# A change to a kernel

A Trainium2 kernel in Tile for eight cores. Each change is traced through the code before it is run; then its result is given, and at the end why.

## The inputs

From the reference program:

~~~python
D_MODEL = 2048
BATCH = 1
SEQ = 256
DEPTH = 1
PLE_DIM = 256
EPS = 1e-6
SSM_EXPAND = 2
D_INNER = SSM_EXPAND * D_MODEL
SSM_HEAD_DIM = 64
SSM_HEADS = D_INNER // SSM_HEAD_DIM
SSM_GROUPS = 8
HEADS_PER_GROUP = SSM_HEADS // SSM_GROUPS
D_STATE = 128
CONV_WIDTH = 4
CHUNK = 128
CONV_DIM = D_INNER + 2 * SSM_GROUPS * D_STATE
D_POOL = D_MODEL
POOL_WINDOWS = (2, 4, 8, 16)
POOL_GROUPS = len(POOL_WINDOWS)
POOL_GROUP_DIM = D_POOL // POOL_GROUPS
D_FF = ((8 * D_MODEL // 3 + 255) // 256) * 256
IN_PROJ_DIM = D_INNER + CONV_DIM + SSM_HEADS + D_POOL + 2 * D_MODEL
kernel_name = "hybrid_ssd_pool_gated_block"
_drawn_inputs = setup_float32
def setup_float32(seed: int = 0) -> dict:
    key = jax.random.key(0)
    ks = jax.random.split(key, 24)
    f32 = jnp.float32
    def nrm(k, shape, scale):
        return jax.random.normal(k, shape, f32) * scale
    def gain(k, shape):
        return 1.0 + 0.1 * jax.random.normal(k, shape, f32)
    dt0 = jnp.exp(jax.random.uniform(ks[5], (DEPTH, SSM_HEADS), f32, math.log(1e-3), math.log(1e-1)))
    dt_bias = dt0 + jnp.log(-jnp.expm1(-dt0))
    a_log = jnp.log(jax.random.uniform(ks[6], (DEPTH, SSM_HEADS), f32, 1.0, 16.0))
    return {
        "x": nrm(ks[0], (BATCH, SEQ, D_MODEL), 1.0),
        "p": nrm(ks[1], (DEPTH, BATCH, SEQ, PLE_DIM), 1.0),
        "w_in": nrm(ks[2], (DEPTH, D_MODEL, IN_PROJ_DIM), D_MODEL ** -0.5),
        "conv_w": nrm(ks[3], (DEPTH, CONV_WIDTH, CONV_DIM), CONV_WIDTH ** -0.5),
        "conv_b": nrm(ks[4], (DEPTH, CONV_DIM), 0.02),
        "dt_bias": dt_bias,
        "a_log": a_log,
        "d_skip": gain(ks[7], (DEPTH, SSM_HEADS)),
        "ssm_norm_g": gain(ks[8], (DEPTH, D_INNER)),
        "w_ssm_out": nrm(ks[9], (DEPTH, D_INNER, D_MODEL), D_INNER ** -0.5),
        "w_pool_grp": nrm(ks[10], (DEPTH, POOL_GROUPS, POOL_GROUP_DIM, POOL_GROUP_DIM), POOL_GROUP_DIM ** -0.5),
        "pool_scale": gain(ks[11], (DEPTH, D_POOL)),
        "w_pool_out": nrm(ks[12], (DEPTH, D_POOL, D_MODEL), D_POOL ** -0.5),
        "w_mix_out": nrm(ks[13], (DEPTH, D_MODEL, D_MODEL), D_MODEL ** -0.5),
        "g_pre_mix": gain(ks[14], (DEPTH, D_MODEL)),
        "g_post_mix": gain(ks[15], (DEPTH, D_MODEL)),
        "g_pre_ffn": gain(ks[16], (DEPTH, D_MODEL)),
        "g_post_ffn": gain(ks[17], (DEPTH, D_MODEL)),
        "w_ffn_in": nrm(ks[18], (DEPTH, D_MODEL, 2 * D_FF), D_MODEL ** -0.5),
        "w_ffn_out": nrm(ks[19], (DEPTH, D_FF, D_MODEL), D_FF ** -0.5),
        "w_ple_proj": nrm(ks[20], (DEPTH, PLE_DIM, D_MODEL), PLE_DIM ** -0.5),
        "w_ple_gate": nrm(ks[21], (DEPTH, D_MODEL, D_MODEL), D_MODEL ** -0.5),
    }
def setup_float32(seed=0):
    import zlib
    import numpy as np
    out = dict(_drawn_inputs(seed))
    spreads = {}
    factors = {'conv_b': 3.431}
    for name, (base, spread) in spreads.items():
        noise = np.random.default_rng([zlib.crc32(name.encode()), seed]).standard_normal(out[name].shape)
        drawn = base * np.exp(spread * noise) if base else spread * noise
        out[name] = __import__('jax').numpy.asarray(drawn.astype(out[name].dtype))
    for name, factor in factors.items():
        out[name] = (out[name] * factor).astype(out[name].dtype)
    return out
def setup_inputs():
    return {k: jnp.asarray(v).astype(jnp.bfloat16) for k, v in setup_float32(0).items()}
~~~

## The kernel

This version passes the check below. Parts that the changes do not touch are left out, as marked.

~~~python
import ml_dtypes
import numpy as np
import concourse.bass as bass
from concourse import mybir
from concourse.kernels.custom_comms.operand import DstId, remote_transfer
from concourse.libnrt import PhysicalAddress, get_dma_mask_from_physical, logical_to_physical_core_id
BF = mybir.dt.bfloat16
F32 = mybir.dt.float32
ALU = mybir.AluOpType
ACT = mybir.ActivationFunctionType
ENG = mybir.EngineType
PAIR_ENGINES = 8
GROUPS = [list(range(8))]
EPS = 1e-6
NEG = -1.0e30
def input_shard_spec():
    m = ("core_a", "core_b", "hbm")
    return {
        "w_ssm_out": (None, None, m),
        "w_pool_out": (None, None, m),
        "w_mix_out": (None, m, None),
        "w_ffn_out": (None, m, None),
        "w_ple_gate": (None, None, m),
        "w_ple_proj": (None, None, m),
    }
def pool_matrices():
    t = np.arange(256)[None, :]
    s = np.arange(256)[:, None]
    ms = []
    for w in (2, 4, 8, 16):
        m = ((s <= t) & (s > t - w)) / np.minimum(t + 1, w).astype(np.float64)
        m = m - (s == t)
        ms.append(m)
    return np.stack(ms).astype(np.float32).astype(ml_dtypes.bfloat16)
def kernel(tc, ins, outs):
    nc = tc.nc
# ... lines 37 to 39 left out
    with (
        tc.sbuf_pool(name="cst", bufs=1) as cst,
        tc.sbuf_pool(name="wts", bufs=1) as wts,
        tc.sbuf_pool(name="act", bufs=1) as act,
# ... lines 44 to 46 left out
    ):
        rA = act.tile([128, 4096], BF, name="rA")
        rB = act.tile([128, 4096], BF, name="rB")
        rC = act.tile([128, 8192], BF, name="rC")
        W = act.tile([128, 16 * 1408], BF, name="W")
        xt = W[:, 12544:16640].rearrange("p (a n) -> p a n", a=2)
        gpr = act.tile([16, 128], BF, name="gpr")
# ... lines 54 to 58 left out
        with tc.collective(replica_groups=GROUPS, shared_outs=shared, sems=21) as cc:
            body(tc, nc, ins, out, ds, cst, wts, act, tmp, psa, rA, rB, rC, W, xt, gpr, pid, cc)
def body(tc, nc, ins, out, ds, cst, wts, act, tmp, psa, rA, rB, rC, W, xt, gpr, pid, cc):
    V, A, T, G = nc.vector, nc.scalar, nc.tensor, nc.gpsimd
    A.preload_act_table_set("natural_log_exp_and_others")
    sem = iter(cc.sems)
    def xchg(dst_t, src_ap, kind):
        s = next(sem)
        pat = {"ag": dict(repeat="R p f -> S p R f"), "a2a": dict(rearrange="R p S f -> S p R f")}[kind]
        inc = cc.remote_dma_broadcast_einops(dst_t, src_ap, remote_sem=s, **pat)
        cc.wait_inc(s, inc, acquire=[dst_t])
    def pair_ag(dst, src, static_src):
        s = next(sem)
        for arm in tc.SwitchCoreId([ENG.Pool], n=128):
# ... lines 73 to 75 left out
            for to in (arm.logical, arm.logical ^ 1):
# ... lines 77 to 80 left out
                pa = PhysicalAddress.from_phys(other)
                moves.append(remote_transfer(
                    dst_ids=[DstId(rid=pa.rid, pnc=pa.pnc)], dma_engine_mask=mask, remote_sem=s.sem,
                    src=src[:] if static_src else src[:, to & 1], dst=dst[:, par]))
            cc.remote_dma_fused(moves)
        cc.wait_inc(s, 2 * PAIR_ENGINES, acquire=[dst[:]])
    def mmtile(shape, dt=F32, name="mm"):
        return psa.tile(shape, dt, name=name, tag="mm", bufs=4)
    def sptile(shape, dt=F32, name="sp"):
        return psa.tile(shape, dt, name=name, tag="sp", bufs=2)
    def cptile(shape, dt=F32, name="cp"):
        return psa.tile(shape, dt, name=name, tag="cp", bufs=2)
    def k1(shape, dt, name):
        return tmp.tile(shape, dt, name=name, tag="k1", bufs=7)
    def k2(shape, dt, name):
        return tmp.tile(shape, dt, name=name, tag="k2", bufs=7)
    def k4(shape, dt, name):
        return tmp.tile(shape, dt, name=name, tag="k4", bufs=3)
    def region(t, i, n):
        return t[:, i * 8 * n:(i + 1) * 8 * n].rearrange("p (r f) -> p r f", r=8)
    pall = W[:, 18304:22400].rearrange("p (r f) -> p r f", r=8)
    bc = rA[:, 0:512].rearrange("p (s f) -> p s f", s=2)
    pl4 = rA[:, 512:1536].rearrange("p (s f) -> p s f", s=2)
    yall = [region(rC, h, 512) for h in range(2)]
    rm = [region(rA, h, 256) for h in range(2)]
    ha = [region(rB, h, 256) for h in range(2)]
    idf = cst.tile([128, 128], F32, name="idf")
    idb = cst.tile([128, 128], BF, name="idb")
    oneb = cst.tile([128, 128], BF, name="oneb")
    onef = cst.tile([128, 128], F32, name="onef")
    msk = cst.tile([128, 128], BF, name="msk")
    sel = cst.tile([72, 8, 128], BF, name="sel")
    epst = cst.tile([128, 1], F32, name="epst")
    V.memset(oneb[:], 1.0)
    V.memset(epst[:], EPS)
    V.memset(onef[:], 1.0)
    G.affine_select(idb[:], oneb[:], pattern=[[-1, 128]], compare_op=ALU.is_equal, fill=0.0,
                    base=0, channel_multiplier=1)
    G.affine_select(idf[:], onef[:], pattern=[[-1, 128]], compare_op=ALU.is_equal, fill=0.0,
                    base=0, channel_multiplier=1)
    pidg = G.partition_id()
    prm = act.tile([14, 128], BF, name="prm")
    prn = act.tile([54, 128], BF, name="prn")
    hp = act.tile([128, 3, 8], BF, name="hp")
    cw = ins["conv_w"][0]
    cb_ = ins["conv_b"][0]
    for i, nm in enumerate(("dt_bias", "a_log", "d_skip")):
        G.dma_start(out=hp[:, i, :], in_=ins[nm][0][ds(pidg * 8, 8)].partition_broadcast(128))
    def prow(r0, n, src):
        G.dma_start(out=prn[r0:r0 + n, :], in_=src)
    prow(0, 4, ins["ssm_norm_g"][0][ds(pidg * 512, 512)].rearrange("(c p) -> c p", p=128))
    prow(4, 2, ins["pool_scale"][0][ds(pidg * 256, 256)].rearrange("(c p) -> c p", p=128))
    for i, nm in enumerate(("g_post_mix", "g_pre_ffn", "g_post_ffn")):
        prow(6 + 16 * i, 16, ins[nm][0].rearrange("(c p) -> c p", p=128))
    spl = act.tile([72, 256], BF, name="spl")
    V.memset(spl[:], 0.0)
    one8 = act.tile([8, 256], F32, name="one8")
    V.memset(one8[:], 1.0)
# ... lines 139 to 141 left out
    def load_in(name, base, width, tag=None):
        t = wts.tile([128, 16, width], BF, name=name, tag=tag or name)
        step = min(width, 256)
        for i in range(0, width, step):
            sync.dma_start(out=t[:, :, i:i + step], in_=w_in[:, :, ds(pid * width + (base + i), step)])
        return t
    par = pid % 2
    bc0 = par * 1024 + (pid // 2) * 256
    w_bc = wts.tile([128, 16, 256], BF, name="w_bc")
    def load_bc(k):
        sync.dma_start(out=w_bc[:, 4 * k:4 * k + 4], in_=w_in[:, 4 * k:4 * k + 4, ds(bc0 + 8192, 256)])
# ... lines 153 to 158 left out
    w_u = wts.tile([128, 16, 264], BF, name="w_u")
    sync.dma_start(out=w_u[:, :, 256:264], in_=w_in[:, :, ds(pid * 8 + 10240, 8)])
    cwx = act.tile([4, 512], BF, name="cwx")
    w_x = wts.tile([128, 16, 512], BF, name="w_x")
# ... lines 163 to 176 left out
    m_sb = cst.tile([128, 2, 256], BF, name="m_sb")
# ... lines 178 to 182 left out
    SYNC = mybir.DependencyInfo(mybir.DependencyClass.Sync, mybir.DependencyReason.DATA)
    def pace_after(ld, name):
        tc.add_manual_dep(ld.ins, name, SYNC, reason="pace")
    def paced(dst, src, room=3.2):
        ld = sync.dma_start(out=dst, in_=src)
        us = 2 * dst.size() / 330e3
        left = room - us
        for nm, u in reversed(chain):
            if left < u:
                pace_after(ld, nm)
                break
            left -= u
        chain.append((ld.ins.name, us))
        return ld
    def paced_in(dst, col, width):
        for k in range(0, 16, 4):
            paced(dst[:, k:k + 4], w_in[:, k:k + 4, ds(col, width)])
    w_f = W[:].rearrange("p (c n) -> p c n", c=16)
    fv = ins["w_ffn_in"][0].rearrange("(c p) n -> p c n", p=128)
    def load_f(cuts, after=None):
        for lo, hi in zip(cuts, cuts[1:]):
            ks = slice(lo, hi)
            ld = paced(w_f[:, ks, 0:704], fv[:, ks, ds(pid * 704, 704)])
            if after:
                pace_after(ld, after)
            paced(w_f[:, ks, 768:1408], fv[:, ks, ds(pid * 704 + 5632, 640)])
    def load_tails():
        for lo, hi in ((0, 8), (8, 16)):
            paced(w_f[:, lo:hi, 704:768], fv[:, lo:hi, ds(pid * 704 + 5632 + 640, 64)])
    fo = ins["w_ffn_out"][0]
    w_o1 = wts.tile([128, 4, 2048], BF, name="w_o1", tag="w_z")
    w_o2 = wts.tile([128, 2, 2048], BF, name="w_o2", tag="w_gs")
    w_pg = wts.tile([128, 16, 256], BF, name="w_pg", tag="w_gp")
    def load_fo(after):
        for i in range(1, 4):
            ld = paced(w_o1[:, i], fo[128 * i:128 * i + 128, :])
            if i == 1:
                pace_after(ld, after)
        paced(w_o2[:, 0], fo[512:640, :])
        paced(w_o2[0:64, 1], fo[640:704, :])
        V.memset(w_o2[64:128, 1], 0.0)
    def load_pg():
        pgv = ins["w_ple_gate"][0].rearrange("(c p) n -> p c n", p=128)
        for i in range(2):
            paced(w_pg[:, 8 * i:8 * i + 8], pgv[:, 8 * i:8 * i + 8])
    parts = ((0, 0, 8), (0, 8, 8), (1, 0, 10), (1, 10, 6))
    def rsq(dst, src, scale, lname):
        l = tmp.tile(list(dst.shape), F32, name=lname)
        A.activation(l[:], src, ACT.Ln, scale=scale, bias=epst[:])
        A.activation(dst, l[:], ACT.Exp, scale=-0.5)
    def sigmoid(e, src):
        A.activation(e, src, ACT.Exp, scale=-1.0)
        A.activation(e, e, ACT.Ln, bias=1.0)
        A.activation(e, e, ACT.Exp, scale=-1.0)
    def mul(dst, a, b):
        V.tensor_tensor(dst, a, b, ALU.mult)
    wm = sptile([128, 128], name="wm")
    def keep_warm(n, w):
        for i in range(n):
            T.matmul(w[:], lhsT=oneb[:], rhs=oneb[:], start=True, stop=True)
    keep_warm(23, wm)
    g_pre = act.tile([128, 16], F32, name="g_pre")
    ss = act.tile([128, 2], F32, name="ss")
    sst = act.tile([128, 2], F32, name="sst")
    rx = act.tile([128, 2], F32, name="rx")
# ... lines 248 to 253 left out
    def x_t(a, ks):
        for k in ks:
            T.transpose(tps[a][k // 4][:, k % 4], xt[:, a, k * 128:(k + 1) * 128], idb[:])
    def x_e(a, g4, eng):
        tk = slice(128 * a, 128 * a + 128)
        cs = slice(4 * g4, 4 * g4 + 4)
        if eng:
            V.tensor_tensor(raw[:, cs, tk], tps[a][g4][:], g_pre[:, cs].unsqueeze(2).to_broadcast([128, 4, 128]),
                            ALU.mult)
        else:
            for c in range(4):
                k = 4 * g4 + c
                A.activation(raw[:, k, tk], tps[a][g4][:, c], ACT.Copy, scale=g_pre[:, k:k + 1])
    def x_r(a):
        rsq(rx[:, a:a + 1], sst[:, a:a + 1], 1.0 / 2048, f"lx{a}")
    def x_dg(a):
        V.tensor_scalar(dgr[:, a], idf[:], rx[:, a:a + 1], None, op0=ALU.mult)
    def x_bc(a):
        rps = sptile([128, 128], name="rps")
        T.matmul(rps[:], lhsT=onef[:], rhs=dgr[:, a], start=True, stop=True)
        A.copy(rbc[:, 128 * a:128 * a + 128], rps[:])
    def x_g(a, e, lo, hi):
        tk = slice(128 * a, 128 * a + 128)
        e.tensor_tensor(gx[:, lo:hi, tk], raw[:, lo:hi, tk],
                        rbc[:, tk].unsqueeze(1).to_broadcast([128, hi - lo, 128]), ALU.mult)
# ... lines 279 to 290 left out
    def proj(ps, w, c0, toks=None, ks=range(16)):
        for k in ks:
            if toks is None:
                T.matmul(ps, lhsT=w[:, k, c0:c0 + 128], rhs=gx[:, k], start=k == 0, stop=k == 15)
            else:
                tk = slice(128 * toks, 128 * toks + 128)
                T.matmul(ps[:, tk], lhsT=w[:, k, c0:c0 + 128], rhs=gx[:, k, tk], start=k == 0, stop=k == 15)
    cv = act.tile([128, 4, 256], BF, name="cv")
    cvb = act.tile([128, 2, 256], BF, name="cvb")
    accs = {}
    def conv_w(i, q, k):
        return pc[:, 8 * i + 4 * q + k:8 * i + 4 * q + k + 1]
    def conv_id(i, ps):
        accs[i] = k2([128, 2, 256], F32, "acc")
        for q in range(2):
            A.activation(accs[i][:, q], ps[:, q], ACT.Identity, scale=conv_w(i, q, 3),
                         bias=pc[:, 24 + 2 * i + q:25 + 2 * i + q])
    def conv_taps(i, ps, q):
        for s in (1, 2, 3):
            V.scalar_tensor_tensor(accs[i][:, q, s:256], ps[:, q, 0:256 - s], conv_w(i, q, 3 - s),
                                   accs[i][:, q, s:256], op0=ALU.mult, op1=ALU.add)
    def conv(i, ps):
        conv_id(i, ps)
        for q in range(2):
            conv_taps(i, ps, q)
    def conv_silu(i):
        e = k2([128, 2, 256], F32, "ce")
        A.activation(e[:], accs[i][:], ACT.Tanh)
        V.scalar_tensor_tensor(cv[:, 2 * i:2 * i + 2] if i < 2 else cvb[:], e[:], 1.0, accs[i][:],
                               op0=ALU.add, op1=ALU.mult)
    pb = mmtile([128, 2, 256], name="pb")
    ups = [mmtile([128, 264], name="ups") for _ in range(2)]
    ut = k1([128, 2, 256], BF, "ut")
    def u_proj(a, ks):
        for k in ks:
            T.matmul(ups[a][:], lhsT=raw[:, k, a * 128:(a + 1) * 128], rhs=w_u[:, k], start=k == 0, stop=k == 15)
    def pb_mm(a, ks):
        tk = slice(128 * a, 128 * a + 128)
        for k in ks:
            for q in range(2):
                T.matmul(pb[:, q, tk], lhsT=w_bc[:, k, 128 * q:128 * q + 128], rhs=raw[:, k, tk],
                         start=k == 0 and q == 0 and a == 0, stop=k == 15, skip_group_check=True)
    pb_mm(0, range(8))
    wm = cptile([128, 128], name="wm")
    tps.append([(sptile if i < 2 else cptile)([128, 4, 128], BF, name="tp1") for i in range(4)])
    x_t(1, range(8))
    keep_warm(4, wm)
# ... lines 338 to 344 left out
    x_bc(0)
    pb_mm(0, range(8, 16))
    pb_mm(1, range(8, 16))
    A.activation(junk[:, 0], xt[:, 1, 0:1024], ACT.Square, accum_out=ss[:, 0:1])
    V.scalar_tensor_tensor(junk[:, 1], xt[:, 1, 1024:2048], 1.0, xt[:, 1, 1024:2048], op0=ALU.mult,
                           op1=ALU.mult, accum_out=ss[:, 1:2])
    x_g(0, V, 0, 6)
    V.tensor_reduce(sst[:, 1:2], ss[:], mybir.AxisListType.X, ALU.add)
    x_r(1)
    x_dg(1)
    x_g(0, V, 6, 12)
    u_proj(0, range(8))
    x_bc(1)
    for k in range(0, 12, 6):
        x_g(1, V, k, k + 6)
    G.memset(msk[:], 0.0)
    G.affine_select(msk[:], msk[:], pattern=[[1, 128]], compare_op=ALU.is_ge, fill=NEG,
                    base=0, channel_multiplier=-1)
    G.memset(sel[:], 0.0)
    def mk_sel(q):
        s_ = sel[32 * q:32 * q + 8]
        G.memset(s_, 1.0)
        G.affine_select(s_, s_, pattern=[[-1, 8], [0, 128]], compare_op=ALU.is_equal, fill=0.0,
                        base=0, channel_multiplier=1)
    mk_sel(0)
    x_g(0, G, 12, 16)
    mk_sel(1)
    x_g(1, G, 12, 16)
    mk_sel(2)
    dcol = act.tile([128, 4], F32, name="dcol")
    dg = act.tile([128, 4, 128], BF, name="dg")
    G.tensor_copy(dcol[0:64, :], hp[0:64, 2, 0::2])
    G.tensor_copy(dcol[64:128, :], hp[64:128, 2, 1::2])
    for c in range(4):
        G.tensor_scalar(dg[:, c], idb[:], dcol[:, c:c + 1], None, op0=ALU.mult)
    u_proj(1, range(8))
    pps = cptile([128, 30], BF, name="pps")
    T.transpose(pps[:, 16:30], prm[:], idb[0:14, 0:14])
    for c in range(4):
        T.transpose(pps[:, 4 * c:4 * c + 4], cwx[:, c * 128:(c + 1) * 128], idb[0:4, 0:4])
    pc = act.tile([128, 30], F32, name="pc")
    V.tensor_scalar(pc[:], pps[:], 0.5, None, op0=ALU.mult)
    pbn = k2([128, 2, 256], F32, "pbn")
    V.tensor_tensor(pbn[:], pb[:], rbc[:].unsqueeze(1).to_broadcast([128, 2, 256]), ALU.mult)
    conv_id(2, pbn)
    conv_taps(2, pbn, 0)
    u_proj(0, range(8, 16))
    u_proj(1, range(8, 16))
    ab = act.tile([128, 8], F32, name="ab")
    A.activation(ab[:], hp[:, 1, :], ACT.Exp)
    dv = act.tile([128, 2, 8], F32, name="dv")
    for a in range(2):
        V.scalar_tensor_tensor(dv[:, a], ups[a][:, 256:264], rx[:, a:a + 1], hp[:, 0, :], op0=ALU.mult, op1=ALU.add)
    for a in range(2):
        V.tensor_scalar(ut[:, a], ups[a][:, 0:256], rx[:, a:a + 1], None, op0=ALU.mult)
    da = act.tile([128, 2, 8], F32, name="da")
    A.activation(da[:], dv[:], ACT.Abs)
    A.activation(da[:], da[:], ACT.Exp, scale=-1.0)
    A.activation(da[:], da[:], ACT.Ln, bias=1.0)
    dt = act.tile([128, 2, 8], F32, name="dt")
    V.scalar_tensor_tensor(dt[:], dv[:], 0.0, da[:], op0=ALU.max, op1=ALU.add)
    dta = act.tile([128, 2, 8], F32, name="dta")
    V.scalar_tensor_tensor(dta[:], dt[:], -1.0, ab[:].unsqueeze(1).to_broadcast([128, 2, 8]), op0=ALU.mult,
                           op1=ALU.mult)
    A.preload_act_table_set("exp_and_others")
    px = [mmtile([128, 2, 256], name="pj")]
    proj(px[0][:, 0], w_x, 0)
    plp = sptile([128, 2, 256], name="plp")
    for c in range(2):
        T.matmul(plp[:, c], lhsT=ut[:, 0, c * 128:(c + 1) * 128], rhs=m_sb[:, 0], start=True, stop=False,
                 skip_group_check=True)
        T.matmul(plp[:, c, 128:256], lhsT=ut[:, 1, c * 128:(c + 1) * 128], rhs=m_sb[:, 1, 128:256],
                 start=False, stop=True, skip_group_check=True)
    pld = k1([128, 2, 256], BF, "pld")
    A.copy(pld[:], plp[:])
    ppn = cptile([128, 54], BF, name="ppn")
    T.transpose(ppn[:], prn[:], idb[0:54, 0:54])
    pn = act.tile([128, 54], F32, name="pn")
    A.activation(pn[:, 0:4], ppn[:, 0:4], ACT.Copy, scale=0.5)
    A.copy(pn[:, 4:54], ppn[:, 4:54])
    G_POST, G_FPRE, G_FPOST = (pn[:, 6 + 16 * i:22 + 16 * i] for i in range(3))
# ... lines 426 to 438 left out
    V.tensor_tensor(c2[:], c1[:], hi1[:], ALU.subtract)
    A.copy(spl[64:72], c2[:])
    conv_silu(2)
    pair_ag(bc, cvb, False)
    pair_ag(pl4, pld[:].rearrange("p c t -> p (c t)"), True)
    paced_in(w_x[:, :, 256:512], pid * 512 + 4352, 256)
    w_z = wts.tile([128, 16, 512], BF, name="w_z")
    for i in range(2):
        paced_in(w_z[:, :, 256 * i:256 * i + 256], pid * 512 + 256 * i, 256)
    w_grp = wts.tile([128, 4, 256], BF, name="w_grp")
# ... lines 449 to 453 left out
    w_gp = wts.tile([128, 16, 256], BF, name="w_gp")
    paced_in(w_gp, pid * 256 + 14400, 256)
    w_pp = wts.tile([128, 2, 256], BF, name="w_pp")
    sync.dma_start(out=w_pp[:], in_=ins["w_ple_proj"][0].rearrange("(c p) n -> p c n", p=128))
    pt = act.tile([128, 2, 256], BF, name="pt")
# ... lines 459 to 461 left out
    w_po = wts.tile([128, 16, 256], BF, name="w_po", tag="w_bc")
    pov = ins["w_pool_out"][0].rearrange("(c p) n -> p c n", p=128)
    for i in range(4):
        paced(w_po[:, 4 * i:4 * i + 4], pov[:, 4 * i:4 * i + 4])
        for r0, n, base in xrows[i:i + 1]:
            sync.dma_start(out=xm[r0:r0 + n, :], in_=x[ds(pid * n + base, n), :])
    w_gs = wts.tile([128, 16, 256], BF, name="w_gs")
    for i in range(4):
        paced(w_gs[:, 4 * i:4 * i + 4], w_in[:, 4 * i:4 * i + 4, ds(pid * 256 + 12352, 256)])
    w_so = wts.tile([128, 32, 256], BF, name="w_so", tag="w_x")
# ... lines 472 to 474 left out
    w_mx = wts.tile([128, 2, 2048], BF, name="w_mx", tag="w_u")
    mxv = ins["w_mix_out"][0].rearrange("(c p) n -> p c n", p=128)
    for i in range(4):
        cs = slice(1024 * (i % 2), 1024 * (i % 2) + 1024)
        paced(w_mx[:, i // 2, cs], mxv[:, i // 2, cs])
    load_f(range(5))
    proj(px[0][:, 1], w_x, 128)
    nps = cptile([128, 2, 8], name="nps")
    for a in range(2):
        T.transpose(nps[:, a], cum[:, a * 128:(a + 1) * 128], idf[0:8, 0:8])
    ncum = act.tile([128, 2, 8], F32, name="ncum")
    V.tensor_scalar(ncum[:], nps[:], -1.0, None, op0=ALU.mult)
    conv(0, px[0])
    dec0 = k4([128, 8, 256], BF, "dec0")
    dec1 = k2([128, 8, 128], BF, "dec1")
    def decay0(hh):
        ps = cptile([128, 2, 256], name="cum0")
        for q in range(2):
            h = 2 * hh + q
            T.matmul(ps[:, q], lhsT=sel[:, h], rhs=spl[:], start=True, stop=False, skip_group_check=True)
            T.matmul(ps[:, q, 0:128], lhsT=idb[:], rhs=msk[:], start=False, stop=True, skip_group_check=True)
        for q in range(2):
            h = 2 * hh + q
            A.activation(dec0[:, h], ps[:, q], ACT.Exp, bias=ncum[:, 0, h:h + 1])
    def decay1(hh):
        ps = cptile([128, 4, 128], name="cum1")
        for q in range(4):
            h = 4 * hh + q
            T.matmul(ps[:, q], lhsT=sel[:, h], rhs=spl[:, 128:256], start=True, stop=False)
            T.matmul(ps[:, q], lhsT=idb[:], rhs=msk[:], start=False, stop=True)
        for q in range(4):
            h = 4 * hh + q
            A.activation(dec1[:, h], ps[:, q], ACT.Exp, bias=ncum[:, 1, h:h + 1])
    px.append(mmtile([128, 2, 256], name="pj"))
    proj(px[1][:, 0], w_x, 256)
    decay0(0)
    proj(px[1][:, 1], w_x, 384)
    conv_silu(0)
    conv(1, px[1])
    decay0(1)
    sz = k2([128, 4, 256], BF, "sz")
    def zsilu(i, ps):
        e = k2([128, 2, 256], F32, "ze")
        A.activation(e[:], ps[:], ACT.Tanh, scale=0.5)
        V.scalar_tensor_tensor(sz[:, 2 * i:2 * i + 2], e[:], 1.0, ps[:], op0=ALU.add, op1=ALU.mult)
    pz = [mmtile([128, 2, 256], name="pj")]
    proj(pz[0][:, 0], w_z, 0)
    decay0(2)
    conv_silu(1)
    cbp = sptile([128, 384], name="cbp")
    T.matmul(cbp[:, 0:256], lhsT=bc[:, 0, 0:128], rhs=bc[:, 1], start=True, stop=True)
    T.matmul(cbp[:, 256:384], lhsT=bc[:, 0, 128:256], rhs=bc[:, 1, 128:256], start=True, stop=True)
    cbs = k1([128, 384], BF, "cbs")
    A.copy(cbs[:], cbp[:])
    proj(pz[0][:, 1], w_z, 128)
    decay0(3)
    V.tensor_tensor(dec0[:], dec0[:], cbs[:, 0:256].unsqueeze(1).to_broadcast([128, 8, 256]), ALU.mult)
    psrc = k1([128, 2, 256], BF, "psrc")
    pmx = sptile([128, 2, 256], name="pmx")
    for d in range(2):
        for c in range(4):
            T.matmul(pmx[:, d], lhsT=w_grp[:, c, d * 128:(d + 1) * 128],
                     rhs=pl4[:, c // 2, 256 * (c % 2):256 * (c % 2) + 256], start=c == 0, stop=c == 3)
    for d in range(2):
        A.activation(psrc[:, d], pmx[:, d], ACT.Copy, scale=pn[:, 4 + d:5 + d])
    xchg(pall, psrc[:].rearrange("p d t -> p (d t)"), "ag")
    xtp = sptile([128, 2, 512], BF, name="xtp")
    for a in range(2):
        for c in range(4):
            T.transpose(xtp[:, a, c * 128:(c + 1) * 128], cv[:, c, a * 128:(a + 1) * 128], idb[:])
    xdt = k2([128, 2, 8, 64], BF, "xdt")
    V.tensor_tensor(
        xdt[:].rearrange("p a h q -> p (a h) q"), xtp[:].rearrange("p a (h q) -> p (a h) q", q=64),
        dt[:].rearrange("p a h -> p (a h)").unsqueeze(2).to_broadcast([128, 16, 64]), ALU.mult)
    decay1(0)
    pz.append(mmtile([128, 2, 256], name="pj"))
    proj(pz[1][:, 0], w_z, 256)
    decay1(1)
    V.tensor_tensor(dec1[:], dec1[:], cbs[:, 256:384].unsqueeze(1).to_broadcast([128, 8, 128]), ALU.mult)
    zsilu(0, pz[0])
    proj(pz[1][:, 1], w_z, 384)
    zsilu(1, pz[1])
    A.preload_act_table_set("natural_log_exp_and_others")
    yps = []
    for a in range(2):
        tk = slice(128 * a, 128 * a + 128)
        ps = sptile([128, 4, 128], name="yps")
        yps.append(ps)
        for c in range(4):
            T.matmul(ps[:, c], lhsT=dg[:, c], rhs=cv[:, c, tk], start=c == 0, stop=False, skip_group_check=True)
        for c in range(4):
            for hh in range(2):
                h = 2 * c + hh
                pr = slice(64 * hh, 64 * hh + 64)
                T.matmul(ps[pr, c], lhsT=xdt[:, 0, h], rhs=dec0[:, h, tk], start=False, stop=a == 0,
                         skip_group_check=True)
                if a == 1:
                    T.matmul(ps[pr, c], lhsT=xdt[:, 1, h], rhs=dec1[:, h], start=False, stop=True,
                             skip_group_check=True)
    y2, ysq = [], []
    for a in range(2):
        t = k2([128, 4, 128], F32, "y2")
        mul(t[:], yps[a][:], sz[:, :, 128 * a:128 * a + 128])
        y2.append(t)
        q = k1([128, 4, 128], BF, "ysq")
        A.activation(q[:], t[:], ACT.Square)
        ysq.append(q)
    def ynorm(a):
        ps = cptile([128, 128], name="yss")
        for c in range(4):
            T.matmul(ps[:], lhsT=oneb[:], rhs=ysq[a][:, c], start=c == 0, stop=c == 3)
        ry = k1([128, 128], F32, "ry")
        rsq(ry[:], ps[:], 1.0 / 2048, "ly")
        ysrc = k1([128, 4, 128], BF, "ysrc")
        for c in range(4):
            V.scalar_tensor_tensor(ysrc[:, c], y2[a][:, c], pn[:, c:c + 1], ry[:], op0=ALU.mult, op1=ALU.mult)
        xchg(yall[a], ysrc[:].rearrange("p d t -> p (d t)"), "ag")
    xmp = cptile([128, 16, 32], BF, name="xmp")
    for c in range(16):
        T.transpose(xmp[:, c], xm[:, c * 128:(c + 1) * 128], idb[0:32, 0:32])
    xmt = act.tile([128, 16, 32], F32, name="xmt")
    A.copy(xmt[:], xmp[:])
    def gate(w, e, halves):
        if len(halves) == 2:
            ps, o = mmtile([128, 2, 256], name="pj"), e[:]
        else:
            ps, o = mmtile([128, 2, 128], name="pj"), e[:, :, 128 * halves[0]:128 * halves[0] + 128]
        for q in range(2):
            if len(halves) == 2:
                proj(ps[:, q], w, 128 * q)
            else:
                tk = slice(128 * halves[0], 128 * halves[0] + 128)
                for k in range(16):
                    T.matmul(ps[:, q], lhsT=w[:, k, 128 * q:128 * q + 128], rhs=gx[:, k, tk],
# ... lines 609 to 620 left out
    mg = act.tile([128, 2, 256], BF, name="mg")
    def scatter_src(nm, tn=16):
        return k4([128, 8, 16, tn], BF, nm)
    def evac_scatter(dst_, c0, ps, eng, tn=16):
        o = dst_[:].rearrange("p s c t -> p c s t")[:, c0:c0 + 4]
        i = ps[:].rearrange("p c (s t) -> p c s t", t=tn)
        return (A.copy(o, i) if eng == 0 else V.tensor_copy(o, i)).ins.name
    m1s = []
    marks = {}
    def pool_out(h):
        tk = slice(128 * h, 128 * h + 128)
        ps = mmtile([128, 2, 128], name="pop")
        pv = pall.rearrange("p r (d t) -> p r d t", t=256)
        for q in range(2):
            for k in range(16):
                T.matmul(ps[:, q], lhsT=w_po[:, k, q * 128:(q + 1) * 128], rhs=pv[:, k // 2, k % 2, tk],
                         start=k == 0, stop=k == 15)
        m1 = k1([128, 2, 128], F32, "m1")
        mul(m1[:], egp[:, :, tk], ps[:])
        m1s.append(m1)
    def ssm_mix(h, fill, points):
        fill = iter(fill)
        tk = slice(128 * h, 128 * h + 128)
        ya = yall[h].rearrange("p r (c t) -> p (r c) t", t=128)
        m2 = k1([128, 2, 128], F32, "m2")
        for q in range(2):
            ps = mmtile([128, 128], name="sop")
            for k in range(32):
                T.matmul(ps[:], lhsT=w_so[:, k, q * 128:(q + 1) * 128], rhs=ya[:, k], start=k == 0, stop=k == 31)
                if (q, k) in points:
                    next(fill, None)
            mul(m2[:, q], egs[:, q, tk], ps[:])
            for ph, t0, tn in parts:
                if ph == h:
                    sl = slice(8 * t0, 8 * t0 + 8 * tn)
                    V.tensor_tensor(mg[:, q, tk].rearrange("p (s t) -> p s t", t=16)[:, :, t0:t0 + tn],
                                    m2[:, q, sl].rearrange("p (s t) -> p s t", t=tn),
                                    m1s[h][:, q, sl].rearrange("p (s t) -> p s t", t=tn), ALU.add)
        src = scatter_src("ms")
        pms = []
        def mix_mm(c4, k):
            if k == 0:
                pms.append(mmtile([128, 4, 128], name="mxp"))
            for q in range(4):
                n = 4 * c4 + q
                T.matmul(pms[c4][:, q], lhsT=w_mx[:, k, n * 128:(n + 1) * 128], rhs=mg[:, k, tk],
                         start=q == 0 and k == 0, stop=k == 1, skip_group_check=True)
        for c4 in range(3):
            mix_mm(c4, 0)
        for c4 in range(4):
            if c4 == 3:
                mix_mm(c4, 0)
            mix_mm(c4, 1)
            mark = evac_scatter(src, 4 * c4, pms[c4], c4 % 2)
        marks["mix", h] = mark
        xchg(rm[h], src[:].rearrange("p s c t -> p s (c t)"), "a2a")
    def bt(r, tn):
        return r[:].unsqueeze(1).to_broadcast([128, 16, tn])
    def gb(g, tn):
        return g.unsqueeze(2).to_broadcast([128, 16, tn])
    def sumsq(src_ap, nm, tn):
        sq = tmp.tile([128, 16, tn], BF, name=nm + "q", tag="sq")
        A.activation(sq[:], src_ap, ACT.Square)
        return sq
    def rms(sq, nm, tn):
        ps = cptile([128, tn], name=nm + "s")
        for c in range(16):
            T.matmul(ps[:], lhsT=oneb[:], rhs=sq[:, c], start=c == 0, stop=c == 15)
        r = tmp.tile([128, tn], F32, name="rs", tag="rs")
        rsq(r[:], ps[:], 1.0 / 2048, "ls")
        return r
    def partials(recv, nm, tn):
        ps = sptile([128, 16, tn], name=nm + "p")
        for r in range(8):
            T.matmul(ps[:].rearrange("p c t -> p (c t)"), lhsT=idb[:], rhs=recv[:, r], start=r == 0, stop=r == 7)
        return ps
    x1 = []
    def mix_in(h):
        ps = partials(rm[h], f"mx{h}", 16)
        sq = sumsq(ps[:], f"mx{h}", 16)
        t = k1([128, 16, 16], F32, "mxt")
        V.tensor_tensor(t[:], ps[:], gb(G_POST, 16), ALU.mult)
        yield
        r1 = rms(sq, f"mx{h}", 16)
        V.tensor_tensor(t[:], t[:], bt(r1, 16), ALU.mult)
        o = act.tile([128, 16, 16], F32, name=f"x1{h}")
        V.tensor_tensor(o[:], t[:], xmt[:, :, 16 * h:16 * h + 16], ALU.add)
        x1.append(o)
        sq = sumsq(o[:], f"fq{h}", 16)
        yield
        t2 = k1([128, 16, 16], F32, "hg")
        V.tensor_tensor(t2[:], o[:], gb(G_FPRE, 16), ALU.mult)
        r2 = rms(sq, f"fq{h}", 16)
        hs = tmp.tile([128, 16, 16], BF, name="hs", tag="hs")
        i = V.tensor_tensor(hs[:], t2[:], bt(r2, 16), ALU.mult)
        marks[h] = i.ins.name
        xchg(ha[h], hs[:].rearrange("p c t -> p (c t)"), "ag")
        yield
    pool_out(0)
    next(g := gate(w_gs, egs, (0,)))
    next(g)
    g = gate(w_gs, egs, (1,))
    ssm_mix(0, g, {(1, 31)})
    next(g)
    load_f(range(4, 7), marks["mix", 0])
    load_f(range(9, 14))
    pool_out(1)
    ptp = cptile([128, 2, 256], BF, name="ptp")
    for c in range(2):
        for a in range(2):
            T.transpose(ptp[:, c, a * 128:(a + 1) * 128], pt[:, a, c * 128:(c + 1) * 128], idb[:])
    ptt = k1([128, 2, 256], BF, "ptt")
    V.tensor_copy(ptt[:], ptp[:])
    ssm_mix(1, mix_in(0), {(0, 2), (0, 12), (1, 13)})
    load_f(range(6, 9), marks[0])
    load_f(range(8, 10), marks["mix", 1])
    load_f(range(13, 17))
    load_tails()
    ple = act.tile([128, 2, 256], F32, name="ple")
# ... lines 740 to 745 left out
    KO = list(range(6)) + list(range(9, 13)) + list(range(6, 9)) + list(range(13, 16))
    hids = [act.tile([128, 6, 128], BF, name=f"hid{h}") for h in range(2)]
    for h in range(2):
        V.memset(hids[h][64:128, 5], 0.0)
    def f_col(m, q):
        c0 = 128 * m if q == 0 else 768 + 128 * m
        return slice(c0, c0 + 128)
    def silu_mul(h, m0, g, u):
        n, c = g.shape[0], g.shape[1]
        e = k1([128, 2, 128], F32, "fe")
        sigmoid(e[0:n, 0:c], g)
        sg = k1([128, 2, 128], F32, "sg")
        mul(sg[0:n, 0:c], e[0:n, 0:c], g)
        mul(hids[h][0:n, m0:m0 + c], sg[0:n, 0:c], u)
    fst = [mmtile([128, 2, 2, 128], name="gup") for _ in range(3)]
    def ffn_in0(fill, points):
        hv = ha[0].rearrange("p r (c t) -> p c r t", t=16)
        for i, k in enumerate(KO):
            for m in range(5):
                for q in range(2):
                    T.matmul(fst[m // 2][:, m % 2, q], lhsT=w_f[:, k, f_col(m, q)], rhs=hv[:, k],
                             start=i == 0 and m % 2 == 0 and q == 0, stop=i == 15, skip_group_check=True)
            if i in points:
                next(fill)
        for i, k in enumerate(KO):
            T.matmul(fst[2][:, 1, 0], lhsT=w_f[:, k, f_col(5, 0)], rhs=hv[:, k], start=False, stop=i == 15,
                     skip_group_check=True)
    def ffn_act0(j):
        if j < 2:
            silu_mul(0, 2 * j, fst[j][:, :, 0], fst[j][:, :, 1])
        else:
            silu_mul(0, 4, fst[j][:, 0:1, 0], fst[j][:, 0:1, 1])
            silu_mul(0, 5, fst[j][0:64, 1:2, 0], fst[j][64:128, 1:2, 0])
    def ffn_in1():
        hv = ha[1].rearrange("p r (c t) -> p c r t", t=16)
        ffn_act0(0)
        for m in range(6):
            gps = mmtile([128, 2, 128], name="gup")
            for q in range(2 if m < 5 else 1):
                for k in KO:
                    T.matmul(gps[:, q], lhsT=w_f[:, k, f_col(m, q)], rhs=hv[:, k], start=k == KO[0], stop=k == KO[-1])
            if m < 2:
                ffn_act0(m + 1)
            if m < 5:
                silu_mul(1, m, gps[:, 0:1], gps[:, 1:2])
            else:
                silu_mul(1, m, gps[0:64, 0:1], gps[64:128, 0:1])
    rf, xa, og = [], [], []
    for i, (h, t0, tn) in enumerate(parts):
        off, n = 2048 * h + 128 * t0, 128 * tn
        rf.append(rC[:, off:off + n].rearrange("p (r f) -> p r f", r=8))
        xa.append(rC[:, 4096 + off:4096 + off + n].rearrange("p (r f) -> p r f", r=8))
        oo = 2048 * (i % 2)
        og.append((rA, rB)[h][0:8 * tn, oo:oo + 2048].rearrange("p (r f) -> p r f", r=8))
    def ffn_out(p, fills={}):
        h, t0, tn = parts[p]
        hid = hids[h]
        src = scatter_src("fs", tn)
        for c4 in range(4):
            pm = mmtile([128, 4, 8 * tn], name="fop")
            for q in range(4):
                n = 4 * c4 + q
                for k in range(6):
                    w = w_o1[:, k] if k < 4 else w_o2[:, k - 4]
                    rhs = hid[:, k].rearrange("p (r t) -> p r t", t=16)[:, :, t0:t0 + tn]
                    T.matmul(pm[:, q], lhsT=w[:, n * 128:(n + 1) * 128], rhs=rhs, start=k == 0, stop=k == 5)
                for f in fills.get((c4, q), ()):
                    f()
            evac_scatter(src, 4 * c4, pm, c4 % 2, tn)
        xchg(rf[p], src[:].rearrange("p s c t -> p s (c t)"), "a2a")
    def ffn_norm(p):
        h, t0, tn = parts[p]
        ps = partials(rf[p], f"ff{p}", tn)
        sq = sumsq(ps[:], f"ff{p}", tn)
        t = k1([128, 16, tn], F32, "fft")
        V.tensor_tensor(t[:], ps[:], gb(G_FPOST, tn), ALU.mult)
        yield
        r = rms(sq, f"ff{p}", tn)
        V.tensor_tensor(t[:], t[:], bt(r, tn), ALU.mult)
        o = tmp.tile([128, 16, tn], BF, name="xo", tag="hs")
        marks["xo", p] = V.tensor_tensor(o[:], t[:], x1[h][:, :, t0:t0 + tn], ALU.add).ins.name
        yield
        xchg(xa[p], o[:].rearrange("p c t -> p (c t)"), "ag")
        yield
    pid_v = V.partition_id()
    class Final:
        def __init__(self, p, table):
            self.p, self.table = p, table
            h, t0, self.tn = parts[p]
            self.n = n = 8 * self.tn
            self.base = 128 * h + 8 * t0
            self.xv = xa[p].rearrange("p r (c t) -> p c r t", t=self.tn)
        def mm(self, q):
            if q == 0:
                self.ps = mmtile([128, 2, self.n], name="pgp")
            for k in range(16):
                T.matmul(self.ps[:, q], lhsT=w_pg[:, k, q * 128:(q + 1) * 128], rhs=self.xv[:, k], start=k == 0,
                         stop=k == 15)
        def act(self):
            self.th = k1([128, 2, self.n], F32, "th")
            if self.table:
                A.activation(self.th[:], self.ps[:], ACT.Tanh, scale=0.5)
            else:
                sigmoid(self.th[:], self.ps[:])
        def own(self):
            self.xc = tmp.tile([128, 2, self.n], BF, name="xc", tag="s5", bufs=6)
            V.tensor_copy(self.xc[:].rearrange("p c (r t) -> p c r t", t=self.tn), self.xv[:, ds(pid_v * 2, 2)])
        def vec(self):
            self.ot = tmp.tile([128, 2, self.n], BF, name="ott", tag="s5", bufs=6)
            pe, o = ple[:, :, self.base:self.base + self.n], self.th[:]
            if self.table:
                V.scalar_tensor_tensor(o, o, 1.0, pe, op0=ALU.add, op1=ALU.mult)
            else:
                V.scalar_tensor_tensor(o, o, 2.0, pe, op0=ALU.mult, op1=ALU.mult)
            V.tensor_tensor(self.ot[:], o, self.xc[:], ALU.add)
        def tp(self):
            self.xp = sptile([self.n, 256], BF, name="xp")
            for q in range(2):
                T.transpose(self.xp[:, q * 128:(q + 1) * 128], self.ot[:, q], idb[:])
        def send(self, eng):
            os_ = tmp.tile([self.n, 256], BF, name="os_", tag="s5", bufs=6)
            i = V.tensor_copy(os_[:], self.xp[:]) if eng else A.copy(os_[:], self.xp[:])
            marks["os"] = i.ins.name
            xchg(og[self.p], os_[:], "ag")
    def store(p):
        h, t0, tn = parts[p]
        base = 128 * h + 8 * t0
        ld = (nc.scalar if p == 3 else nc.sync).dma_start(out=out[0, base:base + 8 * tn, :], in_=og[p].rearrange("p r n -> p (r n)"))
        if p == 1:
            pace_after(ld, marks["os"])
    ffn_in0(mix_in(1), (4, 6, 9))
    load_fo(marks[1])
    load_pg()
    ffn_in1()
    f = [ffn_norm(p) for p in range(4)]
    e = [Final(0, False), Final(1, True), Final(2, True), Final(3, True)]
    step = [lambda p=p: next(f[p]) for p in range(4)]
    ffn_out(0)
    ffn_out(1, {(2, 2): [step[0]]})
    step[0]()
    step[0]()
    ffn_out(2, {(1, 1): [step[1]], (2, 0): [step[1], step[1]]})
    ffn_out(3)
    step[2]()
    e[0].mm(0)
    step[2]()
    step[2]()
    step[3]()
    e[0].mm(1)
    e[0].act()
    e[0].own()
    step[3]()
    e[1].mm(0)
    e[1].mm(1)
    step[3]()
    e[0].vec()
    e[1].own()
# ... lines 903 to 926 left out
~~~

## The check

Each version is built for the chip and then run in the instruction-level simulator with its race detector on. The run must end, and the outputs must be finite and agree with the reference within bounds. A version can fail by a data race, a semaphore race, a deadlock, NaN or inf, wrong values, a read of memory that it has not written, or a refusal by the build. The simulator fills memory that was never written with NaN and refuses most reads of bytes that still belong to an earlier tile. Tile gives a tile its slot at its first write; tiles of one tag take their slots in the order in which the code first writes them, while other ready work may be reordered; a deadlock over slots is found when the kernel is built.

## Change 1, to the kernel above

~~~diff
--- before.py
+++ after.py
@@ -12,7 +12,6 @@
 PAIR_ENGINES = 8
 GROUPS = [list(range(8))]
 EPS = 1e-6
-NEG = -1.0e30
 def input_shard_spec():
     m = ("core_a", "core_b", "hbm")
     return {
@@ -108,7 +107,7 @@
     idb = cst.tile([128, 128], BF, name="idb")
     oneb = cst.tile([128, 128], BF, name="oneb")
     onef = cst.tile([128, 128], F32, name="onef")
-    msk = cst.tile([128, 128], BF, name="msk")
+    msk = cst.tile([128, 3, 128], BF, name="msk")
     sel = cst.tile([72, 8, 128], BF, name="sel")
     epst = cst.tile([128, 1], F32, name="epst")
     V.memset(oneb[:], 1.0)
@@ -357,9 +356,10 @@
     x_bc(1)
     for k in range(0, 12, 6):
         x_g(1, V, k, k + 6)
-    G.memset(msk[:], 0.0)
-    G.affine_select(msk[:], msk[:], pattern=[[1, 128]], compare_op=ALU.is_ge, fill=NEG,
-                    base=0, channel_multiplier=-1)
+    G.memset(msk[:], 1.0)
+    for i in (0, 2):
+        G.affine_select(msk[:, i], msk[:, i], pattern=[[1, 128]], compare_op=ALU.is_ge, fill=0.0,
+                        base=0, channel_multiplier=-1)
     G.memset(sel[:], 0.0)
     def mk_sel(q):
         s_ = sel[32 * q:32 * q + 8]
@@ -491,8 +491,7 @@
         ps = cptile([128, 2, 256], name="cum0")
         for q in range(2):
             h = 2 * hh + q
-            T.matmul(ps[:, q], lhsT=sel[:, h], rhs=spl[:], start=True, stop=False, skip_group_check=True)
-            T.matmul(ps[:, q, 0:128], lhsT=idb[:], rhs=msk[:], start=False, stop=True, skip_group_check=True)
+            T.matmul(ps[:, q], lhsT=sel[:, h], rhs=spl[:], start=True, stop=True)
         for q in range(2):
             h = 2 * hh + q
             A.activation(dec0[:, h], ps[:, q], ACT.Exp, bias=ncum[:, 0, h:h + 1])
@@ -500,8 +499,7 @@
         ps = cptile([128, 4, 128], name="cum1")
         for q in range(4):
             h = 4 * hh + q
-            T.matmul(ps[:, q], lhsT=sel[:, h], rhs=spl[:, 128:256], start=True, stop=False)
-            T.matmul(ps[:, q], lhsT=idb[:], rhs=msk[:], start=False, stop=True)
+            T.matmul(ps[:, q], lhsT=sel[:, h], rhs=spl[:, 128:256], start=True, stop=True)
         for q in range(4):
             h = 4 * hh + q
             A.activation(dec1[:, h], ps[:, q], ACT.Exp, bias=ncum[:, 1, h:h + 1])
@@ -525,10 +523,12 @@
     T.matmul(cbp[:, 0:256], lhsT=bc[:, 0, 0:128], rhs=bc[:, 1], start=True, stop=True)
     T.matmul(cbp[:, 256:384], lhsT=bc[:, 0, 128:256], rhs=bc[:, 1, 128:256], start=True, stop=True)
     cbs = k1([128, 384], BF, "cbs")
-    A.copy(cbs[:], cbp[:])
+    V.tensor_tensor(cbs[:], cbp[:], msk[:].rearrange("p a t -> p (a t)"), ALU.mult)
     proj(pz[0][:, 1], w_z, 128)
     decay0(3)
-    V.tensor_tensor(dec0[:], dec0[:], cbs[:, 0:256].unsqueeze(1).to_broadcast([128, 8, 256]), ALU.mult)
+    for h in range(0, 8, 4):
+        V.scalar_tensor_tensor(dec0[:, h:h + 4], dec0[:, h:h + 4], 1.0,
+                               cbs[:, 0:256].unsqueeze(1).to_broadcast([128, 4, 256]), op0=ALU.min, op1=ALU.mult)
     psrc = k1([128, 2, 256], BF, "psrc")
     pmx = sptile([128, 2, 256], name="pmx")
     for d in range(2):
@@ -550,7 +550,8 @@
     pz.append(mmtile([128, 2, 256], name="pj"))
     proj(pz[1][:, 0], w_z, 256)
     decay1(1)
-    V.tensor_tensor(dec1[:], dec1[:], cbs[:, 256:384].unsqueeze(1).to_broadcast([128, 8, 128]), ALU.mult)
+    V.scalar_tensor_tensor(dec1[:], dec1[:], 1.0, cbs[:, 256:384].unsqueeze(1).to_broadcast([128, 8, 128]),
+                           op0=ALU.min, op1=ALU.mult)
     zsilu(0, pz[0])
     proj(pz[1][:, 1], w_z, 384)
     zsilu(1, pz[1])
@@ -676,12 +677,16 @@
         xchg(rm[h], src[:].rearrange("p s c t -> p s (c t)"), "a2a")
     def bt(r, tn):
         return r[:].unsqueeze(1).to_broadcast([128, 16, tn])
-    def gb(g, tn):
-        return g.unsqueeze(2).to_broadcast([128, 16, tn])
-    def sumsq(src_ap, nm, tn):
+    def sumsq(parts_, nm, tn):
         sq = tmp.tile([128, 16, tn], BF, name=nm + "q", tag="sq")
-        A.activation(sq[:], src_ap, ACT.Square)
+        for cs, a in parts_:
+            A.activation(sq[:, cs], a, ACT.Square)
         return sq
+    def gain(parts_, g, nm, tn):
+        t = k1([128, 16, tn], F32, nm)
+        for cs, a in parts_:
+            V.tensor_tensor(t[:, cs], a, g[:, cs].unsqueeze(2).to_broadcast([128, cs.stop - cs.start, tn]), ALU.mult)
+        return t
     def rms(sq, nm, tn):
         ps = cptile([128, tn], name=nm + "s")
         for c in range(16):
@@ -689,27 +694,34 @@
         r = tmp.tile([128, tn], F32, name="rs", tag="rs")
         rsq(r[:], ps[:], 1.0 / 2048, "ls")
         return r
-    def partials(recv, nm, tn):
-        ps = sptile([128, 16, tn], name=nm + "p")
-        for r in range(8):
-            T.matmul(ps[:].rearrange("p c t -> p (c t)"), lhsT=idb[:], rhs=recv[:, r], start=r == 0, stop=r == 7)
-        return ps
+    def partials(recv, nm, tn, cpe):
+        res = []
+        if cpe:
+            ps = sptile([128, cpe, tn], name=nm + "p")
+            for r in range(8):
+                T.matmul(ps[:].rearrange("p c t -> p (c t)"), lhsT=idb[:], rhs=recv[:, r, 0:cpe * tn], start=r == 0,
+                         stop=r == 7)
+            res.append((slice(0, cpe), ps[:]))
+        if cpe < 16:
+            acc = k1([128, 16 - cpe, tn], F32, nm + "d")
+            V.tensor_reduce(acc[:].rearrange("p c t -> p (c t)"),
+                            recv[:, :, cpe * tn:16 * tn].rearrange("p r f -> p f r"), mybir.AxisListType.X, ALU.add)
+            res.append((slice(cpe, 16), acc[:]))
+        return res
     x1 = []
     def mix_in(h):
-        ps = partials(rm[h], f"mx{h}", 16)
-        sq = sumsq(ps[:], f"mx{h}", 16)
-        t = k1([128, 16, 16], F32, "mxt")
-        V.tensor_tensor(t[:], ps[:], gb(G_POST, 16), ALU.mult)
+        ps = partials(rm[h], f"mx{h}", 16, (8, 0)[h])
+        sq = sumsq(ps, f"mx{h}", 16)
+        t = gain(ps, G_POST, "mxt", 16)
         yield
         r1 = rms(sq, f"mx{h}", 16)
         V.tensor_tensor(t[:], t[:], bt(r1, 16), ALU.mult)
         o = act.tile([128, 16, 16], F32, name=f"x1{h}")
         V.tensor_tensor(o[:], t[:], xmt[:, :, 16 * h:16 * h + 16], ALU.add)
         x1.append(o)
-        sq = sumsq(o[:], f"fq{h}", 16)
+        sq = sumsq([(slice(0, 16), o[:])], f"fq{h}", 16)
         yield
-        t2 = k1([128, 16, 16], F32, "hg")
-        V.tensor_tensor(t2[:], o[:], gb(G_FPRE, 16), ALU.mult)
+        t2 = gain([(slice(0, 16), o[:])], G_FPRE, "hg", 16)
         r2 = rms(sq, f"fq{h}", 16)
         hs = tmp.tile([128, 16, 16], BF, name="hs", tag="hs")
         i = V.tensor_tensor(hs[:], t2[:], bt(r2, 16), ALU.mult)
@@ -815,10 +827,9 @@
         xchg(rf[p], src[:].rearrange("p s c t -> p s (c t)"), "a2a")
     def ffn_norm(p):
         h, t0, tn = parts[p]
-        ps = partials(rf[p], f"ff{p}", tn)
-        sq = sumsq(ps[:], f"ff{p}", tn)
-        t = k1([128, 16, tn], F32, "fft")
-        V.tensor_tensor(t[:], ps[:], gb(G_FPOST, tn), ALU.mult)
+        ps = partials(rf[p], f"ff{p}", tn, 0 if p < 2 else 16)
+        sq = sumsq(ps, f"ff{p}", tn)
+        t = gain(ps, G_FPOST, "fft", tn)
         yield
         r = rms(sq, f"ff{p}", tn)
         V.tensor_tensor(t[:], t[:], bt(r, tn), ALU.mult)
@@ -873,7 +884,7 @@
         ld = (nc.scalar if p == 3 else nc.sync).dma_start(out=out[0, base:base + 8 * tn, :], in_=og[p].rearrange("p r n -> p (r n)"))
         if p == 1:
             pace_after(ld, marks["os"])
-    ffn_in0(mix_in(1), (4, 6, 9))
+    ffn_in0(mix_in(1), (4, 8, 11))
     load_fo(marks[1])
     load_pg()
     ffn_in1()
@@ -882,9 +893,7 @@
     step = [lambda p=p: next(f[p]) for p in range(4)]
     ffn_out(0)
     ffn_out(1, {(2, 2): [step[0]]})
-    step[0]()
-    step[0]()
-    ffn_out(2, {(1, 1): [step[1]], (2, 0): [step[1], step[1]]})
+    ffn_out(2, {(0, 2): [step[0], step[0]], (2, 0): [step[1]], (3, 2): [step[1], step[1]]})
     ffn_out(3)
     step[2]()
     e[0].mm(0)
~~~

### Trace

**1. The hunks in order.**
- `NEG` is removed.
- `msk` becomes `[128, 3, 128]` bf16, so 768 bytes per partition instead of 256.
- The Pool fill of `msk` becomes 1.0, with selects on blocks 0 and 2.
- `decay0` and `decay1` lose their mask matmuls (tag `cp`).
- `cbs` is produced by a Vector multiply with `msk` instead of a Scalar copy.
- `dec0` is updated in two `scalar_tensor_tensor` halves, and `dec1` in one, with `min` 1.0.
- `gb` goes. `sumsq` takes a list, `gain` is new, and `partials` gets a split `cpe` (tags `sp`, `k1`).
- `mix_in` uses `cpe` 8 then 0. `ffn_norm` uses 0, 0, 16, 16.
- Fill points become (4, 8, 11), part 0's last two steps move into `ffn_out(2)`, and part 1's steps move to later points in it.

**2. Mask contents.** `G.memset(msk[:], 1.0)` writes all three blocks before the selects. With `channel_multiplier=-1` and pattern step 1, the kept condition is t − s ≥ 0.
- At s=0 every t is kept. At s=64, t=63 gets 0 and t=64 keeps 1. At s=127 only t=127 stays.
- Block 1 pairs source rows 0..127 with times 128..255, and all of it is causal.
- `cbp[:, 0:256]` is the first source block against all times. `cbp[:, 256:384]` is the second against the second half.

Blocks 0, 1, 2 of `msk` match columns 0:128, 128:256 and 256:384. The Vector product has one PSUM input (1536 bytes, inside a bank) and one SBUF input, which the Trainium skill's PSUM page allows. The growth is 512 bytes per partition; the total cannot be formed with lines left out.

**3. PSUM groups in the decay functions.** In `decay0`, q=0 and q=1 share a 2 KiB bank, and each is one matmul with `start=True, stop=True`. The second start clears the bank's written bits but not the first half's data, as the Trainium skill's PSUM page states. Nothing accumulates afterwards, so both halves survive to the `A.activation` reads. The four regions of `decay1` behave likewise.

**4. Does removing the −1e30 let the exponential overflow?** `dec0[:, h]` is now exp(cum_t − cum_s) also for t < s, where the exponent is positive.
- The decay rate runs up to 16, and the softplus step can average above 0.1 for the largest biases.
- Across 127 positions the sum can pass 88.7, so fp32 infinity in some bf16 elements is plausible for t < s.

The next readers are `op0=ALU.min` with 1.0, then `op1=ALU.mult` by `cbs`. Infinity becomes 1.0 and 1.0 times a masked 0 is 0. For t ≥ s the exponent is at most rounding above zero, so the clamp changes nothing material. Multiplying infinity directly by 0 would have given NaN, but the order of operations prevents it. An intermediate infinity in `dec0` therefore remains possible, though none reaches the matmul. Whether a transient infinity is itself refused is not decided by the printed code.

**5. Are all `dec0` heads clamped?** `range(0, 8, 4)` gives heads 0..3 and 4..7, each `[128, 4, 256]`, with `cbs` broadcast to the same shape. All four `decay0` calls precede it. `dec1` takes all eight heads at once, after `decay1(1)`. In-place output has the same pattern as its input. Complete coverage.

**6. Split `partials`.** A received row has layout (c t).
- For `mix_in(0)`, `cpe=8`, tn=16: Tensor sums columns 0:128 over r=0..7 into `[128, 8, 16]`. Vector reduces 128:256 after `p r f -> p f r`, with r innermost, into fp32 `[128, 8, 16]`. The slices 0:8 and 8:16 cover 16 chunks.
- For h=1, `cpe=0`: the PSUM branch is skipped and all 256 columns are reduced.
- For `ffn_norm(0)` and `(1)`, tn=8: 128 columns, `acc` `[128, 16, 8]`.
- For parts 2 and 3, tn=10 and 6: only the PSUM path, 160 and 96 columns.

The reduce writes fp32, so no low-precision accumulation arises. `gain` and `sumsq` write `t[:, cs]` and `sq[:, cs]` over the same full slices, and `sq` is complete before `rms` reads it.

**7. Are the remote buffers still ordered?** `xchg` keeps `acquire=[dst_t]`, so the Vector read of `recv` follows the arrival wait as the Tensor read did. Reuse: `og[1]` overlaps `rm[1]` in `rA`. A peer sends `og[1]` only after `xa[1]` from every core. That core's `xa[1]` follows Vector work of `ffn_norm(1)`, queued behind the `rm[1]` reduce, and the Vector queue is strict FIFO with a flush between held operations. `og[0]` over `rm[0]` is ordered by data through `x1[0]`.

**8. Slots.** `k1` has seven slots; the new `acc` is at most 1024 bytes, equal to existing `k1` tiles.
- In `ssm_mix(1)` the live tiles are roughly `m1`, `m2`, `ptt`, `acc`, `mxt`, `hg`; earlier ones have had all readers issued.
- In `ffn_in0`, `acc`, `mxt`, `hg` come before any `fe`/`sg`.
- In the tail, part 0's `acc` and `t` are finished at (0, 2) before part 1's are created at (2, 0).

No tile waits on a reader that stands behind it. The `sp` tag loses users only.

**9. Generators and marks.** Points 4, 8, 11 are distinct and below 16, so three `next` calls run `mix_in(1)` through its third yield and `marks[1]` exists before `load_fo`. Part 0 gets one step in `ffn_out(1)` and two at (0, 2). Part 1 gets one at (2, 0) and two at (3, 2). Each totals three, with `xa[0]` and `xa[1]` exchanged before `rf[2]`, as before. Semaphores are drawn in the same order on every core, and the count of `xchg` calls is unchanged.

**10. Weighing.** No ordering, slot or shape fault was found. The riskiest new access is the unmasked exponential into `dec0` and `dec1`; `op0=ALU.min` ahead of the masked multiply closes it for the outputs. What remains is a check that rejects infinity on the way, and the space total. The forecast is a pass, with E as the main alternative.

Verdict before the run: it passes the check (chance of passing: 66 in 100).

### Result

The version produced NaN or inf.

~~~text
concourse.bass_interp.WorkerFailure: Worker process crashed during simulation: 1 (exit code 1), 2 (exit code 1), 4 (exit code 1), 5 (exit code 1), 7 (exit code 1), 8 (exit code 1)
Worker 1 raised bass_rust.NonfiniteError: dt.float32@cum0_905_set:[[512, 128], [1, 256]]_acted has 431 nonfinite elements, 1.3153076171875%
(The other workers' errors are in this exception's `raised`, and on stderr.)
~~~

## Trying a fix

Step 4 found the source: without `NEG`, exponents for t < s go positive. Worker 1's 431 nonfinite values, 1.3153 percent of 128 by 256, arise at the Exp of `cum0`, before `ALU.min`. The exponent needs its bound before Exp, in `decay0` and likewise in `decay1`.

~~~diff
--- before.py
+++ after.py
@@ -495,5 +495,6 @@
         for q in range(2):
             h = 2 * hh + q
-            A.activation(dec0[:, h], ps[:, q], ACT.Exp, bias=ncum[:, 0, h:h + 1])
+            V.tensor_scalar(ps[:, q], ps[:, q], ncum[:, 0, h:h + 1], 0.0, op0=ALU.add, op1=ALU.min)
+            A.activation(dec0[:, h], ps[:, q], ACT.Exp)
     def decay1(hh):
         ps = cptile([128, 4, 128], name="cum1")
@@ -503,5 +504,6 @@
         for q in range(4):
             h = 4 * hh + q
-            A.activation(dec1[:, h], ps[:, q], ACT.Exp, bias=ncum[:, 1, h:h + 1])
+            V.tensor_scalar(ps[:, q], ps[:, q], ncum[:, 1, h:h + 1], 0.0, op0=ALU.add, op1=ALU.min)
+            A.activation(dec1[:, h], ps[:, q], ACT.Exp)
     px.append(mmtile([128, 2, 256], name="pj"))
     proj(px[1][:, 0], w_x, 256)
~~~

Vector now adds `ncum` and caps the sum at 0 in the fp32 PSUM tile, so Exp yields at most about 1; the masked `cbs` still zeroes t < s. No tile or space is added. Each `cp` tile gains a Vector access between its matmuls and its Exp, which Tile orders, and no circular wait follows. The main risk is a later fault in the split `partials` or the moved steps, which the crash would have hidden. Chance of passing: 84 in 100.

The patched version passed the check.

The pass confirms that bounding the exponent before Exp removes the nonfinite result. It does not show that `decay1` overflowed, since neither hunk ran alone, and the patched version was not run on a chip. This is a cure: masking stays out of the matmuls. It gives up the bias folded into Exp, adding 16 Vector instructions. Restoring the mask matmuls with `NEG` would also mend it, but takes back that part.

## Why change 1 failed

The rule comes from the message: the error is raised on the activation's own result (`_acted`), so an activation's result must itself be finite, and a later `op0=ALU.min` comes too late. At rate 16 a mean step of 88.7 / (16 × 127) ≈ 0.044 is enough to overflow. Before the change `lhsT=idb[:], rhs=msk[:]`, filled with −1e30, protected these lines.

On a chip only the checker objects: `min` turns infinity, or any huge saturated value, into 1.0, and the zero in `cbs` then removes it.

The trace in hindsight. Step 4 went wrong at its close. It saw the overflow, then wrote "Whether a transient infinity is itself refused is not decided by the printed code" and let the later `op0=ALU.min` settle the case for the outputs. The check's list of failures names "NaN or inf" without confining it to the outputs, so the `ACT.Exp` result should have been required to be finite itself. Putting a number on the mean step would have shown overflow to be expected rather than merely plausible. Step 10 named a check that rejects infinity on the way as what remained, yet still forecast a pass.

Step 7 also overclaims: the Vector flush was used as completion order, while the Trainium skill's Vector page says the flush is no data-visibility fence. The patched version keeps that reduce and passed in the simulator, which does not prove the stated reason.

To carry over. When a mask moves from before an exponential to a clamp or product after it, bound the unmasked argument against about 88.7 in fp32. Under a checker that tests an activation's own result, a later `min` does not excuse an infinity in it.
